# A change to a kernel

A Trainium2 kernel in raw Bass. Each change is traced through the code before it is run; then its result is given, and at the end why.

## The inputs

From the reference program:

~~~python
D_MODEL = 1024
BATCH = 1
SEQ = 256
DEPTH = 2
GRID_W = 64
N_Q_HEADS = 8
N_KV_HEADS = 2
HEAD_DIM = 64
Q_BLOCK = 128
ROPE_THETA = 10000.0
ATTN_WIDTH = N_Q_HEADS * HEAD_DIM
KV_WIDTH = N_KV_HEADS * HEAD_DIM
SGU_GROUPS = 8
SGU_WIDTH = 512
SGU_GROUP_DIM = SGU_WIDTH // SGU_GROUPS
SGU_CHUNK = 128
Q_END = ATTN_WIDTH
K_END = Q_END + KV_WIDTH
V_END = K_END + KV_WIDTH
Z_END = V_END + 2 * SGU_WIDTH
GA_END = Z_END + D_MODEL
IN_COLS = GA_END + D_MODEL
N_EXPERTS = 64
TOP_K = 8
N_GROUPS = 8
TOPK_GROUPS = 4
EXPERT_FF = 256
SHARED_FF = 256
ROUTED_SCALE = 2.5
MOE_BLOCK = 128
ALPHA = (2 * DEPTH) ** 0.25
BETA = (8 * DEPTH) ** -0.25
CTX_LEN = 256
N_MIXERS = 2
N_ATT = (DEPTH + 1) // 2
N_RWKV = DEPTH // 2
ATT_Q_HEADS = D_MODEL // HEAD_DIM
ATT_KV_HEADS = ATT_Q_HEADS // 4
ATT_GROUP = ATT_Q_HEADS // ATT_KV_HEADS
WINDOW = 128
BLOCK = 128
ROPE_BASE = 10000.0
RWKV_HEADS = D_MODEL // HEAD_DIM
DECAY_LORA = 64
ICLR_LORA = 64
GATE_LORA = 128
D_FF = 4 * D_MODEL
def setup_inputs(seed=0):
    out = dict(first_inputs(seed))
    for name, value in second_inputs(seed + 1).items():
        if name != "x":
            out[name + "_2"] = value
    return out
def setup_inputs(seed=0):
    import zlib
    import numpy as np
    out = dict(_drawn_inputs(seed))
    spreads = {}
    factors = {'q_scale': 8.0,
     'k_scale': 8.0,
     'sgu_ln_g': 8.0,
     'sgu_ln_b': 8.0,
     'b_spatial': 8.0,
     'w_branch_a': 2.785,
     'att_q_gain_2': 8.0,
     'att_k_gain_2': 8.0,
     'att_sink_2': 8.0,
     'rwkv_w1_2': 5.009,
     'rwkv_w2_2': 4.826,
     'rwkv_gn_g_2': 2.769,
     'rwkv_gn_b_2': 28.036}
    for name, (base, spread) in spreads.items():
        noise = np.random.default_rng([zlib.crc32(name.encode()), seed]).standard_normal(out[name].shape)
        drawn = base * np.exp(spread * noise) if base else spread * noise
        out[name] = jnp.asarray(drawn.astype(out[name].dtype))
    for name, factor in factors.items():
        out[name] = (out[name] * factor).astype(out[name].dtype)
    return out
~~~

## The kernel

This version passes the check below. Parts that the changes do not touch are left out, as marked.

~~~python
import math
from itertools import chain, groupby
from contextlib import ExitStack
import numpy as np
import concourse.bass as bass
from concourse import mybir
from concourse.alu_op_type import AluOpType as ALU
ACT = mybir.ActivationFunctionType
F32 = mybir.dt.float32
F32R = mybir.dt.float32r
AX = mybir.AxisListType.X
ALPHA = 4.0 ** 0.25
# ... lines 13 to 36 left out
class Values:
    def __init__(self):
        self.known, self.counting = {}, True
# ... lines 40 to 43 left out
class Signal:
    def __init__(self, sem, at):
        self.sem, self.at, self.n = sem, at, 0
# ... lines 47 to 55 left out
class Banks:
    def __init__(self, tiles):
        self.tiles, self.of = tiles, {}
        self.restart()
    def restart(self):
        self.freed, self.turn, self.among = [() for _ in self.tiles], 0, range(8)
    def take(self, key, *freed):
        i = self.among[self.turn % len(self.among)]
        self.turn += 1
        return self.hold(i, key, *freed)
    def hold(self, i, key, *freed):
        old, self.freed[i], self.of[key] = self.freed[i], freed, self.tiles[i]
        return self.tiles[i], old
class Slots:
    def __init__(self, tiles, places, landed):
        self.places, self.tiles, self.landed, self.of, self.at = places, tiles, landed, {}, {}
        self.restart()
    def restart(self):
        self.used, self.turn, self.size = [() for _ in self.tiles], 0, NRING
    def take(self, key, used):
        i = self.turn % self.size
        self.turn = i + 1
        old, self.used[i], self.of[key], self.at[key] = self.used[i], used, self.tiles[i], self.places[i]
        return i, self.tiles[i], old
# ... lines 80 to 88 left out
class ScalarSteps:
    def __init__(self, e, done):
        self.e, self.done = e, done
# ... lines 92 to 99 left out
class VectorSteps:
    def __init__(self, e, done):
        self.e, self.done = e, done
# ... lines 103 to 105 left out
    def stt(self, out, a, s, b, op0, op1, key=None):
        self.e.wait_ge(*self.done.now())
        self.e.scalar_tensor_tensor(out, a, s, b, op0, op1).then_inc(*self.done(key))
# ... lines 109 to 147 left out
def group(pe, out, pairs, start=True, stop=True):
    ins = None
    for i, (a, b) in enumerate(pairs):
        ins = pe.matmul(out, a, b, start=start and i == 0, stop=stop and i == len(pairs) - 1)
    return ins
def program(nc, D, out):
    ctx = ExitStack()
    with ctx:
        def sb(name, n):
            return ctx.enter_context(nc.sbuf_tensor(name, [128, n], F32))
        at = Values()
# ... lines 159 to 165 left out
        XS = sb("XS", 2048)
# ... lines 167 to 182 left out
        psum = Banks([ctx.enter_context(nc.psum_tensor(f"ps{i}", [128, 512], F32)) for i in range(8)])
# ... lines 184 to 187 left out
        made = signal("pe_made")
# ... lines 189 to 197 left out
        weights = Slots(tiles, place, [signal(f"landed{i}") for i in range(NRING + NEXTRA)])
# ... lines 199 to 202 left out
        mv2 = mod2[:, :].rearrange("p (l v k s) -> p l v k s", l=2, v=6, k=8)
        XC = gates
        X = [XS[:, :].rearrange("p (k t) -> p k t", k=8), XC[:, :].rearrange("p (k t) -> p k t", k=8)]
# ... lines 206 to 209 left out
        def keep_warm(pe, b, n):
            for _ in range(n):
                pe.matmul(b[:, 0:256], ident[:, :], condr[:, 0:256], start=True, stop=True)
# ... lines 213 to 219 left out
        def load(sp, key, used, src, parts=None, also=()):
            i, tile, old = weights.take(key, [used, *also])
            for use in old:
                sp.wait_ge(*at[use])
            if i >= NRING + NAPART and weights.fresh is not None:
                ended(sp, weights.fresh, "pe", "act", "dve")
                weights.fresh = None
            dst = tile[:, 0:src.shape[1]] if parts is None else tile.rearrange("p (a b) -> p a b", a=parts)
            sp.dma_start(dst, src).then_inc(*weights.landed[i](key, 16))
        def freed(pe, old):
            for key in old:
                reach(pe, *at[key])
        def reach(pe, sem, n):
            if reached.get(sem, 0) < n:
                pe.wait_ge(sem, n)
                reached[sem] = n
        VECTORS = [(0, v) for v in range(6)] + [(1, v) for v in range(6)]
        FROM = (2, 8, 12)
        partial = [arena[:, ARENA - (NAHEAD + 1) * 2048 + i * 1024:ARENA - (NAHEAD + 1) * 2048 + i * 1024 + 1024] for i in range(2)]
        def pieces_at(l, i):
# ... lines 240 to 247 stand in the diff
        def partial_dve(dve, do, n):
            u, q, a, w = n // 4, n % 4, partial[n // 4 % 2], weights.of["mod piece", n]
# ... lines 250 to 252 left out
            for k in (2 * q, 2 * q + 1):
# ... lines 254 to 256 left out
                else:
                    do.stt(a, src, cond[:, k:k + 1], a, ALU.mult, ALU.add, ("summed", n) if k % 2 else None)
        def sums_of_partial_pe(pe, u):
# ... lines 260 to 262 left out
            if v in (2, 5):
                for h in range(2):
                    b, old = psum.take(("mod sums", u, h), ("mod added", u, h))
                    freed(pe, old)
                    ins = pe.matmul(b[:, :], ones[:, :], a[:, h * 512:h * 512 + 512], start=True, stop=True)
            else:
                b, old = psum.take(("mod sums", u, 0), ("mod added", u, 0))
# ... lines 270 to 273 left out
        def mods_dve(dve, do, u):
            l, v = VECTORS[u]
            dve.wait_ge(*at["mod sums", u])
            if v in (2, 5):
                dve.wait_ge(*at["gate bias", l, v])
                for h in range(2):
                    dst = gate[v // 3][:, h * 512:h * 512 + 512]
                    do.tt(dst, psum.of["mod sums", u, h][:, :], dst, ALU.add, ("mod added", u, h))
            else:
                o = l * 32 + {0: 0, 1: 1, 3: 2, 4: 3}[v] * 8
                do.stt(mod1[:, o:o + 8], psum.of["mod sums", u, 0][:, 0:8], 1.0 if v in (1, 4) else 0.0,
# ... lines 285 to 348 left out
        class Pump:
            def __init__(self, opens, closes=None):
                self.opens, self.closes, self.open, self.next = opens, closes, None, 0
# ... lines 352 to 410 left out
        def turned_pe(pe, l, which, ready):
            xk = XS[:, :].rearrange("p (t d k) -> p t k d", t=2, k=8)
            for k2 in range(4):
                _, old = psum.take(("turned", l, which, k2), ("turned out", l, which, 2 * k2 + 1))
# ... lines 415 to 443 left out
        def ln_rest(dve, do, key, t, g, bvec, dst, i):
            f = slice(i * 1024, i * 1024 + 1024)
            do.stt(t[:, f], t[:, f], LN[1][:, i, 0:1], g, ALU.subtract, ALU.mult)
            dve.wait_ge(*at["ln root", key, i])
            do.rcp(LN[2][:, i:i + 1], LN[2][:, i:i + 1])
            do.stt(dst[:, f], t[:, f], LN[2][:, i:i + 1], bvec, ALU.mult, ALU.add, ("ln", key, i))
# ... lines 450 to 470 left out
        def rope_act(act, do, key, nt, nh):
            ss = small[:, 64:64 + nt * nh].rearrange("p (t h) -> p t h", t=nt)
# ... lines 473 to 481 stand in the diff
                self.top, self.low, self.sums, self.rest = (small[:, o:o + 64] for o in (200, 264, 328, 392))
            def weights_of(self, h, t):
                return self.P[(2 * h + t) % 8][:, 0:256 * self.spans[h]]
            def sink(self, G):
                o = 8 * (G % 2)
                return bc(self.sinks[:, o:o + 8], 2, 2)
            def order(self):
                late, back = [], []
                def used(h, g):
                    yield "values", h, g
                    if h % 8 == 7 and g == self.spans[h] - 1:
                        yield "group", h // 8, 0
                        back.append(h // 8)
                def finish(h):
                    for g in range(self.spans[h]):
# ... lines 497 to 500 left out
                for h in range(self.n):
                    yield "scores", h, 0
                    yield "pump", h, 0
                    if h % 8 == 7 and self.sinks is not None:
                        yield "sinks", h // 8, 0
                    if h > 1:
                        yield from finish(h - 2)
                    if back and h % 8 > 2:
                        yield "back", back.pop(0), 0
# ... lines 510 to 512 left out
                for G in back:
                    yield "back", G, 0
            def buffer(self, h, g):
# ... lines 516 to 522 stand in the diff
                if what == "scores":
                    nk = 256 * H.spans[h]
# ... lines 525 to 530 stand in the diff
                            o = 128 - 128 * t
# ... lines 532 to 539 stand in the diff
                    reach(pe, *at[name, "p", h, 1])
                    for c in range(2):
                        for t in range(2):
# ... lines 543 to 545 left out
                elif what == "values":
                    if h % 8 == 0 and g == 0:
                        for t in range(2):
                            _, old = psum.hold(6 + t, (name, "o", h // 8, t), (name, "o out", h // 8, t))
# ... lines 550 to 552 left out
                    for t in range(2):
                        for c in range(2):
                            o = ti * 512 + c * 256 + t * 128
                            ins = pe.matmul(psum.of[name, "o", h // 8, t][:, h % 8 * 64:h % 8 * 64 + 64],
                                            H.PT[:, o:o + 128], H.v(h, 2 * g + c), start=g == 0 and c == 0,
                                            stop=g == H.spans[h] - 1 and c == 1)
                    ins.then_inc(*made((name, "values", h, g)))
                elif what == "back":
                    for i in range(2):
                        b, old = psum.take((name, "back", h, i), (name, "back out", h, i))
# ... lines 563 to 565 left out
                        for a in range(2):
                            for t in range(2):
                                o = (2 * i + a) * 128
                                ins = pe.transpose(b[:, a * 256 + t * 128:a * 256 + t * 128 + 128],
                                                   H.O[:, h, t, o:o + 128], ident[:, :])
                        ins.then_inc(*made((name, "back", h, i)))
            psum.among = range(8)
        def attend_out(eng, do, mine, H, what, h, g):
            name = H.name
            if what == "turn":
                ti, before = H.buffer(h, g)
                if ti == mine:
# ... lines 578 to 580 left out
                    do.cp(H.PT[:, ti * 512:ti * 512 + 512], psum.of[name, "turned", h, g][:, 0:512],
                          (name, "turned out", h, g))
            if what == "back":
# ... lines 584 to 595 stand in the diff
                    if H.sinks is None:
                        do.ts(H.low[:, two], H.top[:, two], -0.125, None, ALU.mult, None, (name, "max", h))
                    else:
                        i = h % 16
                        do.ts(H.low[:, two], H.top[:, two], 0.125, H.sinks[:, i:i + 1], ALU.mult, ALU.max)
                        do.ts(H.low[:, two], H.low[:, two], -1.0, None, ALU.mult, None, (name, "max", h))
                elif what == "sinks":
# ... lines 603 to 610 stand in the diff
                        dve.wait_ge(*at[name, "rest exp", h])
                        do.tt(H.sums[:, all_], H.sums[:, all_], H.rest[:, all_], ALU.add)
                    do.rcp(H.sums[:, all_], H.sums[:, all_])
                    by = H.sums[:, all_].rearrange("p (a t) -> p a t", t=2)
                    dve.wait_ge(*at[name, "values", 8 * h + 7, H.spans[8 * h + 7] - 1])
                    for t in range(2):
                        do.tt(H.O[:, h, t, :].rearrange("p (a v) -> p a v", a=8),
                              psum.of[name, "o", h, t][:, :].rearrange("p (a v) -> p a v", a=8), bc(by[:, :, t], 2, 64),
                              ALU.mult, (name, "o out", h, t))
                attend_out(dve, do, 0, H, what, h, g)
        def attend_act(act, H):
            do, name = ScalarSteps(act, acted), H.name
            for what, h, g in H.order():
                if what == "scores":
                    act.wait_ge(*at[name, "max", h])
                    if h > 3:
                        act.wait_ge(*at[name, "turned", h - 4, H.spans[h - 4] - 1])
                    for t in range(2):
                        i = 2 * h + t
                        do.act(H.weights_of(h, t), psum.of[name, "s", h, t][:, 0:256 * H.spans[h]], ACT.Exp,
                               (name, "p", h, t), bias=H.low[:, i:i + 1], scale=0.125, accum=H.sums[:, i:i + 1])
                elif what == "sinks":
# ... lines 633 to 642 left out
        class MixerMemory:
            def __init__(self):
                (self.hT, self.PQ, self.PQt, self.Z, self.GS, self.qT, self.kT, self.oaT, self.obT, self.yT,
                 self.PP, self.PT, self.gain, self.tabs, self.sg, self.sbv, self.lg, self.lb, self.ws, self.TM) = carve(
                    0, 2048, 1536, 1280, 2048, 4096, 1024, 512, 1024, 1024, 2048, 8 * 256, 2 * 512, 640, 256,
                    512, 512, 1024, 1024, 1024, 1536)
                self.hv = self.hT.rearrange("p (k t) -> p k t", k=8)
                self.PQv = self.PQ.rearrange("p (t n) -> p t n", t=2)
                self.Zv = self.Z.rearrange("p (t n) -> p t n", t=2)
                self.GSv = self.GS.rearrange("p (m t) -> p m t", m=16)
                self.q4 = self.PQv[:, :, 0:640].rearrange("p t (h d) -> p t h d", h=10)
                self.t4 = self.PQt.rearrange("p (t h d) -> p t h d", t=2, h=10)
                self.tb = self.tabs.rearrange("p (c t d) -> p c t d", c=2, t=2)
                self.g3 = self.gain.rearrange("p (h d) -> p h d", h=10)
                self.qv = self.qT.rearrange("p (a t) -> p a t", a=4)
                self.kv = self.kT.rearrange("p (a t) -> p a t", a=2)
                self.oav = self.oaT.rearrange("p (a t) -> p a t", a=4)
                self.obv = self.obT.rearrange("p (c t) -> p c t", c=4)
                self.yv = self.yT.rearrange("p (c t) -> p c t", c=8)
                self.wsv = self.ws.rearrange("p (g i) -> p g i", g=8)
# ... lines 663 to 827 left out
        def mixer_dve(dve, pump, l):
# ... lines 829 to 831 left out
            else:
                for n in range(4 * FROM[0]):
                    partial_dve(dve, do, n)
                for u in range(FROM[0]):
                    mods_dve(dve, do, u)
            turned_out(dve, do, 0, M.hT, l, 0)
            def modulations(*steps_):
                for i in steps_:
                    for n in pieces_at(l, i):
                        partial_dve(dve, do, n)
                    for u in vector_at(l, i):
                        mods_dve(dve, do, u)
            for i in range(3):
                modulations(i)
                for t in range(2):
                    dve.wait_ge(*at["pz", l, i, t])
                    do.cp(M.PQv[:, t, i * 256:i * 256 + 256], psum.of["pz", l, i, t][:, 0:256], ("pz out", l, i, t))
# ... lines 849 to 854 left out
            modulations(3, 4, 5, 6, 7)
# ... lines 856 to 867 left out
            dve.wait_ge(*at["sgu root", l])
            do.rcp(rz, rz)
            for t in range(2):
# ... lines 871 to 877 stand in the diff
            attend_dve(dve, pump, mixer_heads(l))
            for gg in range(2):
                bs = vec(f"b_sp{l}")[:, 4 * gg:4 * gg + 4]
# ... lines 881 to 896 left out
            for t in range(2):
                for i in range(4):
# ... lines 899 to 902 left out
                    do.stt(z, XS[:, t * 1024 + i * 256:t * 1024 + i * 256 + 256], ALPHA, z, ALU.mult, ALU.add)
# ... lines 904 to 911 left out
        class ExpertMemory:
            def __init__(self):
                (self.hT, self.lg, self.lb, xe0, xe1, self.HA, self.HX, sw0, sw1, self.Gt, self.GtR, self.sc, self.sl,
                 self.mk, self.gt, self.gm, self.gs, self.sid, self.order) = carve(
                    NROUND, 2048, 1024, 1024, 2048, 2048, 1024, 1024, 512, 512, 130, 130, 128, 128, 128, 256, 16, 128, 128,
                    353, end=ARENA - NEXTRA * 2048)
                self.rank_at, self.key_row, self.caps, self.iota = (
                    self.order[:, i:j] for i, j in ((0, 64), (64, 128), (128, 192), (192, 320)))
                self.key_col, self.index = self.order[:, 320:321], self.order[:, 321:353]
                self.mkT, self.GtT = xe1[0:64, 0:256], xe1[0:64, 256:512]
                self.keys, self.moved, self.at = xe1[0:64, 512:576], xe1[0:64, 576:640], xe1[0:64, 640:642]
                self.XE, self.SelW = (xe0, xe1), (sw0, sw1)
                self.XH, self.XL, self.YH, self.YL, st0, st1, sa0, sa1 = (
                    rounded[:, i:j] for i, j in ((0, 2048), (2048, 4096), (4096, 5120), (5120, 6144), (6144, 6400),
                                                 (6400, 6656), (6656, 7168), (7168, 7680)))
                self.SelA, self.ST = (sa0, sa1), (st0, st1)
                self.ws = self.gt[:, 200:201], self.gt[:, 201:202]
                self.HP, self.HTT = self.HX[:, 0:256], self.HX[:, 256:512]
                self.hv = self.hT.rearrange("p (k t) -> p k t", k=8)
                self.rv = rw.rearrange("p (k e) -> p k e", k=8)
                self.sv = self.sid.rearrange("p (t e) -> p t e", t=2)
                self.gtv = self.Gt.rearrange("p (t e) -> p t e", t=2)
                self.grv = self.GtR.rearrange("p (t e) -> p t e", t=2)
        E = ExpertMemory()
        ACC = 4
# ... lines 937 to 966 left out
        def expert_rows(eng, name, l, e, first=FIRST):
# ... lines 968 to 991 left out
        def moe_pe(pe, l):
# ... lines 993 to 1019 left out
            pe.matmul(b[:, n:2 * n], ones[:, :], E.mk[:, o:o + n], start=False, stop=True).then_inc(*made(("first places", l)))
# ... lines 1021 to 1066 left out
            def places():
# ... lines 1068 to 1074 left out
                pe.matmul(b[:, 128:192], ones[:, :], E.mk[:, 64:128], start=False, stop=True).then_inc(*made(("places", l)))
            for p, new, Q, ks in rounds(l):
# ... lines 1077 to 1086 left out
                else:
                    _, old = psum.hold(1, ("st", l, 0), ("st out", l, 0))
# ... lines 1089 to 1094 left out
                ins.then_inc(*made(("turned back", l, p)))
# ... lines 1096 to 1105 left out
                if new is not None:
                    out = [("htt", l, new)] + [("st out", l, new + 1)] * (new < NR - 1)
                    _, old = psum.hold(new % 2, ("gu", l, new), *out)
# ... lines 1109 to 1113 left out
                if p < 0:
                    places()
                    for i in range(4):
                        _, old = psum.hold(ACC + i, ("sum", l, i), ("sum out", l, i))
# ... lines 1118 to 1132 left out
                def block():
                    for e in range(64):
                        for t in range(2):
                            _, old = psum.hold((p % 2, 2)[t], ("over gu", l, e, t), ("over h", l, e, t))
# ... lines 1137 to 1164 left out
                if new == SHARE:
                    _, old = psum.hold(p % 2, ("shared up", l), ("shared h", l, 1))
# ... lines 1167 to 1179 left out
                def add(nh):
# ... lines 1181 to 1186 left out
                    ins.then_inc(*made(("added", l, p, nh)))
# ... lines 1188 to 1197 left out
        def moe_act(act, l):
# ... lines 1199 to 1220 left out
            for p, new, Q, ks in rounds(l):
                if p >= 0:
                    act.wait_ge(*at["st out", l, p])
                    for nh in range(2):
                        act.wait_ge(*at["yd", l, p, nh])
                        if p:
                            act.wait_ge(*at["added", l, p - 1, nh])
# ... lines 1228 to 1250 left out
        def moe_dve(dve, l):
# ... lines 1252 to 1261 left out
            sc, sl, mk, gt, gm, gs, Gt, sid = E.sc, E.sl, E.mk, E.gt, E.gm, E.gs, E.Gt, E.sid
# ... lines 1263 to 1315 left out
            dve.wait_ge(*at["first places", l])
# ... lines 1317 to 1344 left out
            for p, new, Q, ks in rounds(l):
                if p >= 0:
                    dve.wait_ge(*at["turned back", l, p])
                    do.cp(E.HTT, psum.tiles[p % 2][:, 0:256], ("htt", l, p))
                if new is not None:
                    b1 = psum.tiles[p % 2]
                    dve.wait_ge(*at["turned back", l, p])
# ... lines 1352 to 1393 left out
            dve.wait_ge(*at["added", l, NR - 1, 0])
            gated(0, 0)
            dve.wait_ge(*at["added", l, NR - 1, 1])
# ... lines 1397 to 1404 left out
        def norm_pe(pe, key, s, sq, *waits):
# ... lines 1406 to 1408 left out
            group(pe, b[:, 0:256], [(ones[:, :], sq[:, k, :]) for k in range(8)]).then_inc(*made((key, "squares", s)))
# ... lines 1410 to 1438 left out
        def eighths_act(act, do, key, l, which, streams, m, added):
            for k in range(8):
                act.wait_ge(*at[*added, k])
# ... lines 1442 to 1478 left out
        def add_gated(do, l, which, mt, b, nseg, key):
            for s in range(nseg):
                x = X[s][:, mt, :]
                do.stt(x, b[:, s * 256:s * 256 + 256], mv2[:, l, 3 * which + 2, mt, s:s + 1], x, ALU.mult, ALU.add,
                       key if s == nseg - 1 else None)
        class MlpMemory:
            def __init__(self, nseg):
                self.W = W = nseg * 256
                hT, h1, *self.sq = carve(0, 8 * W, 32 * W, *[2048] * nseg)
                *self.Rs, self.AB = carve(8 * W + 32 * W + 2048 * nseg, *[256] * nseg, 16)
                self.hT, self.sq = hT.rearrange("p (k t) -> p k t", k=8), [a.rearrange("p (k t) -> p k t", k=8) for a in self.sq]
                self.h1 = h1.rearrange("p (s k t) -> p k s t", s=nseg, k=32)
                self.last = range(nseg - 1, -1, -1)
# ... lines 1492 to 1546 left out
        def mlp_act(act, l, nseg, before):
            do, m = ScalarSteps(act, acted), MLP[l]
            eighths_act(act, do, ("mlp", l), l, 1, range(nseg), m, (before + " added",))
# ... lines 1550 to 1554 left out
        def mlp_dve(dve, pump, l, nseg, before):
# ... lines 1556 to 1566 left out
            for s in m.last:
                for mt in range(8):
                    x = X[s][:, mt, :]
# ... lines 1570 to 1573 left out
                    do.stt(x, psum.of["mlp", l, s, mt][:, 0:256], mv2[:, l, 5, mt, s:s + 1], x, ALU.mult, ALU.add,
                           ("mlp added", l, s, mt))
                    if s:
                        later_mods_dve(dve, do, 16 + 2 * mt)
                        later_mods_dve(dve, do, 17 + 2 * mt)
                if s:
                    context_dve(dve, do)
# ... lines 1581 to 1587 stand in the diff
                    0, 4096, 6144, 5120, 4096, 2048, 4096, 1024, 128, 256, 512, 512, 16, 256, 16, 2048, end=ARENA - 4096)
                self.oT, = carve(ARENA - 4096, 4096)
                self.sq = [v8(self.PP[:, s * 2048:s * 2048 + 2048]) for s in range(2)]
                self.xT = self.qT[:, 0:2048]
                self.hv = v8(self.hT)
                self.PQv = self.PQ.rearrange("p (t n) -> p t n", t=4)
                self.q4 = self.PQv[:, :, 0:1280].rearrange("p t (h d) -> p t h d", h=20)
                self.t4 = self.tm.rearrange("p (t h d) -> p t h d", t=4, h=20)
                self.tb = self.tabs.rearrange("p (c t d) -> p c t d", c=2, t=2)
                self.own = own.rearrange("p (m c t d) -> p m c t d", m=2, c=2, t=2)
                self.qv = v8(self.qT)
                self.kv = self.kT.rearrange("p (a t) -> p a t", a=4)
                self.ov = v8(self.oT)
                self.mk = self.mask.rearrange("p (t n) -> p t n", t=2)
            def dst_of(self, s, k):
# ... lines 1603 to 1615 stand in the diff
            pool.dma_start(B.tabs, D["rope2"]).then_inc(*tables["attention"](None, 16))
            pool.dma_start(B.mask, D["mask"]).then_inc(*tables["attention"](None, 16))
            pool.dma_start(B.sk, D["sink"].partition_broadcast(128)).then_inc(*tables["attention"]("attention", 16))
        def attention_sp(sp, pump):
            pump.until(1, 0, 0, 1, 2)
            weights.size = 7
            load(sp, "ctx", ("columns", 1, 3), D["ctx"].rearrange("(t p) n -> p t n", p=128), 2)
            for i in QKV:
                load(sp, ("wqkv", i), ("qkv", i, 1), D["wqkv"][i])
            weights.size = NRING
# ... lines 1626 to 1632 stand in the diff
        def sums_of(i, t):
            o = 64 + t * 20 + i * 4
            return small[:, o:o + 4]
        def turning_pe(pe, s, src, warm=0):
            sv = src.rearrange("p (t n) -> p t n", t=2)
            for k2 in range(4):
                b, old = psum.take(("columns", s, k2), ("columns out", s, k2))
                freed(pe, old)
                if k2 == 0 and warm:
                    keep_warm(pe, b, warm)
# ... lines 1643 to 1649 left out
        def attention_pe(pe, pump):
            reach(pe, *at["ctx"])
            turning_pe(pe, 1, weights.of["ctx"])
            norm_pe(pe, "qkv", 1, B.sq[1])
# ... lines 1654 to 1656 left out
            for i, t in BLOCKS:
                if (i, t) == (5, 2):
                    norm_pe(pe, "qkv", 0, B.sq[0])
# ... lines 1660 to 1665 left out
                group(pe, b[:, 0:256], [(B.hv[:, k, t * 128:t * 128 + 128], w[:, k, :]) for k in range(8)]) \
                    .then_inc(*made(("qkv", i, t)))
            for a in TURNS:
# ... lines 1669 to 1671 left out
                for t in range(4):
                    if a < 8:
                        src = B.q4[:, t, 2 * a:2 * a + 2, :].rearrange("p h d -> p (h d)")
                    else:
# ... lines 1676 to 1695 stand in the diff
            act.wait_ge(*at["sum out", 1, 3])
            for k2 in range(4):
                act.wait_ge(*at["columns", 1, k2])
                do.cp(XC[:, k2 * 512:k2 * 512 + 512], psum.of["columns", 1, k2][:, :], ("columns out", 1, k2))
            norm_act(act, do, "qkv", 0, 0, 1, B.sq[1], B.R, B.AB, B.dst_of)
            ended(act, ("moe", 1), "dve")
            for k2 in (1, 3):
                act.wait_ge(*at["columns", 0, k2])
                do.cp(B.xT[:, k2 * 512:k2 * 512 + 512], psum.of["columns", 0, k2][:, :], ("columns out", 0, k2))
            norm_act(act, do, "qkv", 0, 0, 0, B.sq[0], B.R, B.AB, B.dst_of, at["x turned"])
            for i, t in BLOCKS:
                act.wait_ge(*at["qkv", i, t])
                if i != 5:
                    do.act(B.tm[:, t * 1280 + i * 256:t * 1280 + i * 256 + 256], psum.of["qkv", i, t][:, 0:256], ACT.Square,
                           ("qkv squares", i, t))
                do.cp(B.PQv[:, t, i * 256:i * 256 + 256], psum.of["qkv", i, t][:, 0:256], ("qkv out", i, t))
# ... lines 1712 to 1715 left out
            for a in TURNS[1::2]:
                act.wait_ge(*at["qkT 2", a])
                do.cp(B.qv[:, a, :] if a < 8 else B.kv[:, a - 8, :], psum.of["qkT 2", a][:, :], ("qkT 2 out", a))
            attend_act(act, b_heads())
            end("attention", "act", acted)
        def attention_dve(dve, pump):
# ... lines 1722 to 1724 left out
            norm_dve(dve, do, "qkv", 0, 0, 1, B.sq[1], B.R, B.AB, B.dst_of)
            for k2 in (0, 2):
                dve.wait_ge(*at["columns", 0, k2])
                do.cp(B.xT[:, k2 * 512:k2 * 512 + 512], psum.of["columns", 0, k2][:, :], ("columns out", 0, k2))
            dve.wait_ge(*at["columns out", 0, 3])
            do.cp(XS[:, :], B.xT, "x turned")
            norm_dve(dve, do, "qkv", 0, 0, 0, B.sq[0], B.R, B.AB, B.dst_of)
# ... lines 1732 to 1735 left out
            dve.wait_ge(*at["attention"])
            for m in range(2):
                g = B.gain[:, 64 * m:64 * m + 64]
                do.tt(B.own[:, m, 0], B.tb[:, 0], bc(g, 1, 2), ALU.mult)
                for n in range(2):
                    for t in range(2):
                        do.tt(halves(B.own[:, m, 1, t])[n], halves(B.tb[:, 1, t])[n], halves(g)[1 - n], ALU.mult)
            for i, t in BLOCKS:
                if i == 5:
                    continue
                x, y, m = B.q4[:, t, 4 * i:4 * i + 4, :], B.t4[:, t, 4 * i:4 * i + 4, :], i // 4
# ... lines 1747 to 1750 left out
                if t < 2:
                    for n in range(2):
                        do.tt(halves(y)[n], halves(x)[1 - n], bc(halves(B.own[:, m, 1, t])[n], 1, 4), ALU.mult)
                    do.tt(x, x, bc(B.own[:, m, 0, t], 1, 4), ALU.mult)
                    do.tt(x, x, y, ALU.add)
                else:
                    do.tt(x, x, bc(B.gain[:, 64 * m:64 * m + 64], 1, 4), ALU.mult)
# ... lines 1758 to 1760 left out
                if i == 4:
                    do.cp(B.TM[:, t * 512:t * 512 + 512].rearrange("p (g r d) -> p g r d", g=4, r=2), bc(x, 2, 2),
                          ("roped 2", 4, t))
# ... lines 1764 to 1773 stand in the diff
                r, k_, kk, b_, sg0, sg1, vT, z0, z1, self.cs, self.bo, self.kvec = carve(
                    0, *[2048] * 7, 512, 512, 1088, 128, 8)
                self.base = 7 * 2048 + 1024 + 1088 + 128 + 8
                self.r, self.k, self.kk, self.b, self.vT = (v8(a) for a in (r, k_, kk, b_, vT))
                self.sg = v8(sg0), v8(sg1)
                self.Z = [z.rearrange("p (a v) -> p a v", a=8) for z in (z0, z1)]
                xg, xx, aT, mixa, mixb, mixc, kd, lo0, lo1, s0, s1, self.rows, self.R1 = carve(
                    self.base, *[2048] * 7, *[256] * 4, 512, 256)
                mixv, self.AB = carve(self.base + 18480 - 2048, 2048, 16)
                self.xx, self.aT, self.xg = v8(xx), v8(aT), v8(xg)
                self.mixed = v8(mixa), v8(mixb), v8(mixc), v8(mixv)
                self.sq = self.r, self.mixed[0]
                self.Rs = stage[:, 256:512], self.R1
                self.h, self.shift = X[1], (self.r, self.xx)
                self.low = lo0, lo1
                self.Y = self.sg
                self.kd = v8(kd)
                self.SG = s0, s1
                self.G = [v8(tiles[3]), v8(tiles[4])]
                self.tq, self.var = zip(*[carve(self.base + d * 9240, 2048, 512) for d in range(2)])
                self.tq = [v8(a) for a in self.tq]
                self.bonus = X[1]
# ... lines 1796 to 1798 left out
        class ScanBuffers:
            def __init__(self, d):
                (AR, BK, GB, GK, GL0, GL1, Xn, Xt, Y, BN, KN, VN, C, Ep, pc) = carve(
                    R.base + d * 9240, *[1024] * 4, *[512] * 9, 520, 16)
                self.AR, self.BK, self.GB, self.GK = (
                    a.rearrange("p (a e t) -> p a e t", a=8, e=2) for a in (AR, BK, GB, GK))
                self.GL = [v8(GL0), v8(GL1)]
                self.Xn, self.Xt, self.Y, self.BN, self.KN, self.VN, self.C = (v8(a) for a in (Xn, Xt, Y, BN, KN, VN, C))
                self.T, self.U = self.GL[0], self.Y
                self.Ep = v8(Ep)
                self.after, self.until = (self.Ep[:, :, d:d + 64], self.Ep[:, :, 1 - d:65 - d])
                self.pc = [pc[:, i * 8:i * 8 + 8] for i in range(2)]
                c0 = d * 512
                self.mG = R.cs[:, c0:c0 + 128].rearrange("p (e t) -> p e t", e=2)
                self.level = [R.cs[:, c0 + 128 + 64 * i:c0 + 192 + 64 * i] for i in range(6)]
                self.I = R.cs[:, 1024:1088]
        SB = [ScanBuffers(d) for d in range(2)]
        def rwkv_pool(pool):
# ... lines 1817 to 1819 left out
            pool.dma_start(tri[:, 0:160], D["heads"]).then_inc(*tables["scan"]("scan", 16))
# ... lines 1821 to 1855 left out
        def features_pe(pe, s):
# ... lines 1857 to 1859 left out
            def lora(name, src, m, n, low, nd):
# ... lines 1861 to 1865 left out
                group(pe, b[0:n, 0:256], [(w[:, k, :], src[:, k, :]) for k in range(8)]).then_inc(*made(("low " + name, s)))
# ... lines 1867 to 1892 left out
            if s == 0:
                wide(0, R.mixed[0])
                for d in range(2):
# ... lines 1896 to 1900 left out
                    group(pe, b[:, 0:256], [(w[:, k, :], R.xg[:, k, :]) for k in range(8)]).then_inc(*made(("gate low", d)))
# ... lines 1902 to 1917 left out
        def spread_pe(pe, key, rows, ready):
            reach(pe, *at[ready])
            for j in range(4):
                _, old = psum.take((key, "spread", j), (key, "spread out", j))
# ... lines 1922 to 1928 left out
        def spread_dve(dve, do, key, dst, done=None):
# ... lines 1930 to 2048 left out
        def in_turn(s, first, second, beside=()):
# ... lines 2050 to 2077 left out
        def scan_pe(pe, s, d):
# ... lines 2079 to 2084 left out
            def heads(b, lhs, rhs, start=True, stop=True, cross=False):
# ... lines 2086 to 2571 left out
        weights.fresh = None
        for engine in (sync, tensor, scalar, vector, pool):
            engine(rehearsal)
        at.counting = False
# ... lines 2576 to 2597 left out
def layout(I):
    I = {k: np.asarray(v) for k, v in I.items()}
# ... lines 2600 to 2677 left out
def layout2(I):
    A = {}
    first = cols_i(I["ada_w_2"][0])[0:20]
# ... lines 2681 to 2730 left out
    D, given = {}, {}
    for name, a in arrays.items():
        D[name] = nc.dram_tensor("in_" + name, a.shape, F32, kind="ExternalInput").ap()
# ... lines 2734 to 2739 left out
~~~

## The check

Each version is built for the chip and then run in the instruction-level simulator with its race detector on. The run must end, and the outputs must be finite and agree with the reference within bounds. A version can fail by a data race, a semaphore race, a deadlock, NaN or inf, wrong values, a read of memory that it has not written, or a refusal by the build. The simulator fills memory that was never written with NaN and refuses most reads of bytes that still belong to an earlier tile.

## Change 1, to the kernel above

~~~diff
--- before.py
+++ after.py
@@ -240,8 +240,8 @@
             first = 4 * FROM[l] + 2 * i
             return range(first, min(first + 2, 4 * FROM[l + 1]))
         def vector_at(l, i):
-            u = FROM[l] + i // 2 - 1
-            return [u] if i > 0 and i % 2 == 0 and u < FROM[l + 1] else []
+            u = FROM[l] + (i - 3) // 2
+            return [u] if i > 2 and i % 2 and u < FROM[l + 1] else []
         def partial_sp(sp, n):
             l, v = VECTORS[n // 4]
             load(sp, ("mod piece", n), ("summed", n), D["w_ada"][l, v * 4 + n % 4])
@@ -473,9 +473,9 @@
             act.wait_ge(*at["rms sum", key])
             do.act(ss, ss, ACT.Sqrt, ("rms root", key), bias=eps6[:, 0:1], scale=1.0 / 64)
         class Heads:
-            def __init__(self, name, spans, q, k, v, PP, PT, O, out, mask=None, sinks=None, pumps=1):
+            def __init__(self, name, spans, q, k, v, PP, PT, O, out, mask=None, sinks=None, warm=lambda h: 0):
                 self.name, self.spans, self.q, self.k, self.v, self.PT, self.out = name, spans, q, k, v, PT, out
-                self.mask, self.sinks, self.pumps, self.n = mask, sinks, pumps, len(spans)
+                self.mask, self.sinks, self.warm, self.n = mask, sinks, warm, len(spans)
                 w = 256 * max(spans)
                 self.P = [PP[:, i * w:i * w + w] for i in range(8)]
                 self.O = O.rearrange("p (g t n) -> p g t n", g=self.n // 8, t=2)
@@ -516,7 +516,7 @@
                 n = sum(self.spans[:h]) + g
                 places = [(hh, gg) for hh in range(self.n) for gg in range(self.spans[hh])]
                 return n % 2, places[n - 2] if n > 1 else None
-        def attend_pe(pe, pump, H):
+        def attend_pe(pe, pump, H, between=None):
             name = H.name
             psum.among = range(6)
             for what, h, g in H.order():
@@ -525,6 +525,8 @@
                     for t in range(2):
                         b, old = psum.take((name, "s", h, t), (name, "p", h, t))
                         freed(pe, old)
+                        if t == 0:
+                            keep_warm(pe, b, H.warm(h))
                         masked = H.mask is not None and H.spans[h] > 1
                         ins = pe.matmul(b[:, 0:nk], H.q(h, t), H.k(h), start=True, stop=not masked)
                         if masked:
@@ -532,8 +534,9 @@
                             ins = pe.matmul(b[:, o:o + 128], ident[:, :], H.mask[:, t, o:o + 128], start=False, stop=True)
                         ins.then_inc(*made((name, "s", h, t)))
                 elif what == "pump":
-                    for _ in range(H.pumps):
-                        pump()
+                    pump()
+                    if between:
+                        between(h)
                 elif what == "turn":
                     b, old = psum.take((name, "turned", h, g), (name, "turned out", h, g))
                     freed(pe, old)
@@ -584,12 +587,14 @@
                 eng.wait_ge(*at[name, "back", h, mine])
                 do.cp(H.out(h)[:, 2 * mine:2 * mine + 2, :],
                       psum.of[name, "back", h, mine][:, :].rearrange("p (a t) -> p a t", a=2), (name, "back out", h, mine))
-        def attend_dve(dve, pump, H):
+        def attend_dve(dve, pump, H, between=None):
             do, name = VectorSteps(dve, formed), H.name
             for what, h, g in H.order():
                 two = slice(2 * h, 2 * h + 2)
                 all_ = slice(16 * h, 16 * h + 16)
                 if what == "scores":
+                    if between:
+                        between(h)
                     for t in range(2):
                         dve.wait_ge(*at[name, "s", h, t])
                         do.red(H.top[:, 2 * h + t:2 * h + t + 1], psum.of[name, "s", h, t][:, 0:256 * H.spans[h]], ALU.max)
@@ -603,8 +608,7 @@
                     do.tt(H.rest[:, all_].rearrange("p (a t) -> p a t", t=2), H.sink(h),
                           H.low[:, all_].rearrange("p (a t) -> p a t", t=2), ALU.add, (name, "rest", h))
                 elif what == "pump":
-                    for _ in range(H.pumps):
-                        pump()
+                    pump()
                 elif what == "group":
                     dve.wait_ge(*at[name, "p", 8 * h + 7, 1])
                     if H.sinks is not None:
@@ -871,7 +875,7 @@
                 do.ts(Zv[:, t, 512:1024], Zv[:, t, 512:1024], zm[:, t, 0:1], rz[:, t:t + 1], ALU.subtract, ALU.mult)
             do.tt(Zv[:, :, 512:1024], Zv[:, :, 512:1024], bc(M.sg, 1, 2), ALU.mult)
             do.tt(Zv[:, :, 512:1024], Zv[:, :, 512:1024], bc(M.sbv, 1, 2), ALU.add, ("sgu normed", l))
-            modulations(8, 9, 10, 11, 12)
+            modulations(8, 9, 10, 11, 12, 13)
             for a in (0, 2):
                 dve.wait_ge(*at["qkT", l, a])
                 do.cp(M.qT[:, 0:512] if a == 0 else M.kT[:, 0:512], psum.of["qkT", l, a][:, 0:512], ("qkT out", l, a))
@@ -1581,7 +1585,10 @@
             end(("mlp", l), "dve", formed)
         def v8(a):
             return a.rearrange("p (k t) -> p k t", k=8)
+        OUT_AT = range(20, 28)
         class AttentionMemory:
+            def first(self, h):
+                return 1 - h // 16
             def __init__(self):
                 (self.hT, self.PQ, self.tm, self.qT, self.kT, self.PP, self.PT, self.gain, self.tabs, own, self.mask, self.sk,
                  self.R, self.AB, self.TM) = carve(
@@ -1603,13 +1610,14 @@
                 return self.hv[:, k, s * 256:s * 256 + 256]
         B = AttentionMemory()
         def b_heads():
-            return Heads("att", [2] * 16 + [1] * 16,
+            return Heads("att", [1] * 16 + [2] * 16,
                          lambda h, t: B.qv[64 * (h % 2):64 * (h % 2) + 64, h % 16 // 2,
-                                           h // 16 * 256 + t * 128:h // 16 * 256 + t * 128 + 128],
-                         lambda h: B.kv[64 * (h % 2):64 * (h % 2) + 64, h % 16 // 4, h // 16 * 256:512],
-                         lambda h, c: B.PQv[:, h // 16 * 2 + c, 1280 + 64 * (h % 16 // 4):1344 + 64 * (h % 16 // 4)],
+                                           B.first(h) * 256 + t * 128:B.first(h) * 256 + t * 128 + 128],
+                         lambda h: B.kv[64 * (h % 2):64 * (h % 2) + 64, h % 16 // 4, B.first(h) * 256:512],
+                         lambda h, c: B.PQv[:, B.first(h) * 2 + c, 1280 + 64 * (h % 16 // 4):1344 + 64 * (h % 16 // 4)],
                          B.PP, B.PT, B.tm[:, 0:4096],
-                         lambda G: B.ov[:, G % 2 * 4:G % 2 * 4 + 4, G // 2 * 256:G // 2 * 256 + 256], B.mk, B.sk)
+                         lambda G: B.ov[:, G % 2 * 4:G % 2 * 4 + 4, B.first(8 * G) * 256:B.first(8 * G) * 256 + 256], B.mk, B.sk,
+                         lambda h: 0 if h in OUT_AT else 1)
         def attention_pool(pool):
             ended(pool, ("moe", 1), "pe")
             pool.dma_start(B.gain, D["gain2"].partition_broadcast(128)).then_inc(*tables["attention"](None, 16))
@@ -1626,7 +1634,7 @@
             for _ in range(32):
                 pump()
             for i in range(4):
-                load(sp, ("w_o", i), ("attended", 2 * i + 1), D["w_o"][i])
+                load(sp, ("w_o", i), ("attended", 2 * i + 1, 0), D["w_o"][i])
         QKV = (4, 5, 0, 1, 2, 3)
         BLOCKS = [(i, t) for i in QKV for t in (2, 3)] + [(i, t) for t in (0, 1) for i in QKV]
         TURNS = (8, 9, 10, 11, 0, 1, 2, 3, 4, 5, 6, 7)
@@ -1676,20 +1684,31 @@
                         src = B.TM[:, t * 512 + (a - 8) * 128:t * 512 + (a - 8) * 128 + 128]
                     ins = pe.transpose(b[:, t * 128:t * 128 + 128], src, ident[:, :])
                 ins.then_inc(*made(("qkT 2", a)))
+            b, old = psum.take("heads warm")
+            freed(pe, old)
+            keep_warm(pe, b, 6)
             for a in (6, 7):
                 reach(pe, *at["qkT 2 out", a])
-            attend_pe(pe, pump, b_heads())
+            def projected(mt, s, *done):
+                w = weights.of["w_o", mt // 2].rearrange("p (k c) -> p k c", k=8)
+                reach(pe, *at["w_o", mt // 2])
+                b, old = psum.take(("attended", mt, s), ("attention added", mt, *done))
+                freed(pe, old)
+                c = mt % 2 * 128
+                group(pe, b[:, 0:256], [(w[:, k, c:c + 128], B.ov[:, k, s * 256:s * 256 + 256]) for k in range(8)]) \
+                    .then_inc(*made(("attended", mt, s)))
+            def context_out(h):
+                if h in OUT_AT:
+                    for G in range(2):
+                        for i in range(2):
+                            reach(pe, *at["att", "back out", G, i])
+                    projected(h - OUT_AT[0], 1, "context")
+            attend_pe(pe, pump, b_heads(), context_out)
             for G in range(4):
                 for i in range(2):
                     reach(pe, *at["att", "back out", G, i])
-            for i in range(4):
-                w = weights.of["w_o", i].rearrange("p (k c) -> p k c", k=8)
-                reach(pe, *at["w_o", i])
-                for c in range(2):
-                    b, old = psum.take(("attended", 2 * i + c), ("attention added", 2 * i + c))
-                    freed(pe, old)
-                    group(pe, b[:, :], [(w[:, k, c * 128:c * 128 + 128], B.ov[:, k, :]) for k in range(8)]) \
-                        .then_inc(*made(("attended", 2 * i + c)))
+            for mt in range(8):
+                projected(mt, 0)
             end("attention", "pe", made)
         def attention_act(act):
             do = ScalarSteps(act, acted)
@@ -1764,10 +1783,17 @@
             for a in TURNS[0::2]:
                 dve.wait_ge(*at["qkT 2", a])
                 do.cp(B.qv[:, a, :] if a < 8 else B.kv[:, a - 8, :], psum.of["qkT 2", a][:, :], ("qkT 2 out", a))
-            attend_dve(dve, pump, b_heads())
+            def context_added(h):
+                mt = h - OUT_AT[0] - 1
+                if 0 <= mt < 8:
+                    x = X[1][:, mt, :]
+                    dve.wait_ge(*at["attended", mt, 1])
+                    do.stt(x, psum.of["attended", mt, 1][:, 0:256], mv2[:, 0, 2, mt, 1:2], x, ALU.mult, ALU.add,
+                           ("attention added", mt, "context"))
+            attend_dve(dve, pump, b_heads(), context_added)
             for mt in range(8):
-                dve.wait_ge(*at["attended", mt])
-                add_gated(do, 0, 0, mt, psum.of["attended", mt], 2, ("attention added", mt))
+                dve.wait_ge(*at["attended", mt, 0])
+                add_gated(do, 0, 0, mt, psum.of["attended", mt, 0], 1, ("attention added", mt))
             end("attention", "dve", formed)
         class ScanMemory:
             def __init__(self):
~~~

### Trace

**1. Hunks in order.**
- `vector_at`: vectors are summed at odd steps from 3, one step later than before.
- `Heads`: `pumps` becomes `warm`, and `pump()` now runs once per head.
- `attend_pe`: `keep_warm` into the score bank at t=0; `between(h)` after `pump()`.
- `attend_dve`: `between(h)` before the score reductions.
- `modulations(8, …, 13)` gains step 13.
- `OUT_AT = range(20, 28)`; `first(h) = 1 - h // 16`; `b_heads` puts the 16 context heads first.
- `w_o` slot use becomes `("attended", 2 * i + 1, 0)`.
- `attention_pe`: a `"heads warm"` bank; projection split by stream, the context half inside the heads.
- `attention_dve`: context additions inside the heads; the final loop takes stream 0 with `nseg` 1.

**2. Modulation steps.** Layer 0 has pieces 8 to 31: step 0 gives 8,9, step 1 gives 10,11, step 11 gives 30,31. Vector 2 is complete after step 1 and is now summed at step 3; step 13 gives u = 2 + 10//2 = 7, the last. Layer 1 gives u = 8 to 11 at steps 3, 5, 7, 9. Is `partial[u % 2]` overwritten too soon? Vector 4 first writes `partial[0]` at step 4. At step 3 `mods_dve` passed `dve.wait_ge(*at["mod sums", 2])`, so the tensor engine has finished reading vector 2. Vector 6 starts at step 8, after vector 4's wait at step 7. The distance holds. The vector engine covers 0–2, 3–7 and 8–13. The tensor engine's loop is left out. `IN_COLS` is 3840, or 15 blocks of 256, which would include step 13, but that is an inference.

**3. `pumps` to `warm`.** The old `b_heads` passed nothing after `B.sk`, so its `pumps` was 1 and one `pump()` keeps the count of 32. `mixer_heads` is left out.

**4. Reordered heads.** h=0: span 1, first=1, queries 256:512, keys 256:512, value tiles 2,3. h=15 is the same with its own head. h=16: span 2, first=0, queries 0:256, keys 0:512, value tiles 0 to 3. Out: G=0,1 write columns 256:512 and G=2,3 write 0:256, with chunks `G%2*4`. The old pairs appear in another order. The sink index `h % 16` and `8 * (G % 2)` still fit. `weights_of` slices 256 or 512 of a 512-wide buffer, and the act-side wait uses `H.spans[h - 4] - 1`, so it follows the new spans.

**5. Warm matmuls in score banks.** Could they race with a reader? `freed(pe, old)` stands before `keep_warm(pe, b, H.warm(h))`, and the real matmul follows on the same engine with `start=True`. The Trainium skill's page on PSUM says matmuls complete in program order and that a first matmul overwrites, so the warm values are lost. For `"heads warm"`, the bank's readers are awaited first; its empty `freed` tuple leaves only tensor-engine writes before the next taker. The operands are those `keep_warm` already has; where `condr` lives is not printed.

**6. Is the context output complete at h=20?** Head 15 is finished at h=17, and its values come by about h=18 because of `late`. Group 1 then enters `back`; 18%8=2 is too small, so it is yielded at h=19. Group 0 goes at h=11. At pump 20 the tensor engine waits for `"back out"` of G=0,1, i=0,1. Both copying engines reach those entries in the same order before scores 20, and need only tensor instructions already issued. No cycle there. `B.ov` columns 256:512 are then read while later groups write 0:256: disjoint bytes.

**7. Banks among six.** Around h=20 the takes run s20a, s20b, att20, tu18a, tu18b, s21a, s21b, att21, tu19a. att21 is six takes after s20b and waits for `p(20,1)`, which needs scores 20 only. tu19a follows att20 by six and waits for `("attention added", 0, "context")`. The vector engine does that at the start of scores 21, after waiting for `("attended", 0, 1)`, already issued. At h=27 come att27, two turns, two backs, s28a, s28b; s28b waits for the addition of mt 7, which `context_added(28)` performs before waiting for s28. The last trip closes too. Each of mt 0 to 7 is added, at h=21 to 28.

**8. Can `w_o` arrive by h=20?** The load stands after `for _ in range(32): pump()` on the sync queue. If each pump loaded one piece into a short ring, `w_o` 0 would wait for pieces near 31, used at pumps the tensor engine has not reached, and everything would stop. The pump body and `NRING` are left out. What is printed: `first = cols_i(I["ada_w_2"][0])[0:20]` is 20 pieces, four per vector, and `pump.until(1, 0, 0, 1, 2)` reads as finishing vectors 0, 1, 2 of layer 0 first. That would leave at most eight pieces for attention, spent long before head 20. Step numbers up to 31 also go to `later_mods_dve` in the MLP. The printed lines lean to no cycle without proving it.

**9. The gate read early.** `context_added` reads `mv2[:, 0, 2, mt, 1:2]` at h=21. On the same reading of `until`, vector 2 is already formed. If instead the gate came from pumps in attention, twelve pieces at one per head would still end before h=21.

**10. Context stream and keys.** `X[1]` is `XC`, copied by the scalar engine before norm and qkv of that stream; the wait on `("attended", mt, 1)` comes downstream of both. `scalar_tensor_tensor` has one PSUM tensor, one SBUF tensor and a pointer scalar, the same form as `add_gated`. `("attention added", mt)` still exists from the final loop, later on the same vector queue than all context additions, so readers waiting for it are covered for both streams. `("attended", 2 * i + 1, 0)` is the last read of `w_o` piece i, since context reads precede it in tensor order.

**11. Weighing.** Heads, banks, partial sums and keys close on printed lines. The riskiest new access is the `w_o` read at head 20, closed by `reach(pe, *at["w_o", mt // 2])` as to data, and as to progress only by the inferred size of the pump. A hang there is the likeliest failure, with the unseen tensor step 13 next. The expectation is a pass.

Verdict before the run: it passes the check (chance of passing: 72 in 100).

### Result

The version passed the check. It also gave the right result on a Trainium2 chip.

## Why change 1 passed

A near version deadlocked:

~~~text
DeadlockException: Deadlock detected!
simulate(): machine quiescent with 40 timeline(s) still parked — deadlock:
  core 0 I-21214: parked on SemWait { wait: SyncWait { sync_type: semaphore, id: 107, ant_name: Some("dve_did"), wait_mode: sem_ge_imm, wait_value: Some(1457), wait_reg: None }, receive_overhead_ns: 29 }
  core 0 I-39559: parked on SemWait { wait: SyncWait { sync_type: semaphore, id: 107, ant_name: Some("dve_did"), wait_mode: sem_ge_imm, wait_value: Some(1456), wait_reg: None }, receive_overhead_ns: 4 }
[cut]
~~~

From that version to this one:

~~~diff
--- before.py
+++ after.py
@@ -594,4 +594,6 @@
                 all_ = slice(16 * h, 16 * h + 16)
                 if what == "scores":
+                    if between:
+                        between(h)
                     for t in range(2):
                         dve.wait_ge(*at[name, "s", h, t])
@@ -608,6 +610,4 @@
                 elif what == "pump":
                     pump()
-                    if between:
-                        between(h)
                 elif what == "group":
                     dve.wait_ge(*at[name, "p", 8 * h + 7, 1])
~~~

The easiest break is the bank ring of six (`psum.among = range(6)`) at the last projection. After the take for `("attended", 7, 1)` in pump 27 come two turns, two `back` takes and two score takes for head 28. The sixth, for `(name, "s", 28, 1)`, reuses that bank, so `freed(pe, old)` waits for `("attention added", 7, "context")`.

That addition runs in `context_added(28)`. Here the vector engine calls `between(h)` at `"scores"`, before `dve.wait_ge(*at[name, "s", h, t])`, so it frees the bank without needing the scores.

The near version called it after `pump()`, behind the wait for score (28, 1). The tensor engine could not issue that score until the addition, and the addition stood behind the score: a cycle.

The message fits. The two values of `dve_did` are adjacent: 1456 is likely `("max", 28)`, awaited by the scalar engine, and 1457 likely the addition, awaited by the tensor engine. The message does not name the engines. The rule comes from the code: a bank's next taker waits for its release, which must not sit behind a wait on that taker.

The trace in hindsight. The forecast was right. Step 7 decided it: it counted the sixth take after the last projection as s28b and closed it with `context_added(28)` running before the wait for s28, the very order the near version lacked. 

Step 11 ranked the `w_o` load as the likeliest hang; the near deadlock was in the bank ring instead, which step 7 had closed. Step 8 rested on left-out pump lines and a guess at the remaining pieces, step 9 used the same guess, and step 2 inferred the tensor engine's step 13. The pass settles these for progress and values, and the chip gave the right result too.

To carry over. When work that frees a PSUM bank is inserted into an interleaved loop, count takes around the ring to its next taker at every trip, including those with extra takes, and check that the freeing instruction does not stand behind a wait on that taker in its own queue.
